# Two transformer layers with differential attention, gated convolution and MLP

A Trainium2 kernel in raw Bass, and a series of changes to it. Each change is traced through the code, then its result is given.

The sync engine loads weight slabs alternately into the two halves of `w_raw`. In `split`, gpsimd turns each slab into an F32R value `w_hi` and its residual `w_lo`, and PE multiplies hi and lo parts into PSUM. `w_landed`, `w_ready` and `w_used` pass each half from load to split to matmul and back. ScalarE and VectorE empty PSUM and carry out norms, softmax, rotary embedding, convolution taps and gates, while gpsimd also does the convolution's head taps and part of the rotary step. Tensors share SBUF regions at fixed offsets, so hand-written semaphores order every reuse, and `Count` chains make an engine wait for its own earlier results.

## The inputs

The reference program's inputs, by name, type and shape:

~~~text
x: float32 [1, 512, 1024]
meta_tokens: float32 [16, 1024]
norm_mix: float32 [2, 1024]
w_in: float32 [2, 1024, 7168]
b_glu: float32 [2, 2048]
conv_w: float32 [2, 31, 1024]
conv_b: float32 [2, 1024]
conv_ln_g: float32 [2, 1024]
conv_ln_b: float32 [2, 1024]
w_pw: float32 [2, 1024, 1024]
b_pw: float32 [2, 1024]
q_norm: float32 [2, 64]
k_norm: float32 [2, 64]
lambdas: float32 [2, 4, 64]
subln: float32 [2, 128]
w_o: float32 [2, 1024, 1024]
norm_mlp: float32 [2, 1024]
w_up: float32 [2, 1024, 4096]
w_down: float32 [2, 4096, 1024]
~~~

## The kernel

This version passes the check below. Parts that the changes do not touch are left out, as marked.

~~~python
import math
from contextlib import ExitStack
import numpy as np
import concourse.bass as bass
from concourse import mybir
ACT = mybir.ActivationFunctionType
ALU = mybir.AluOpType
AX_X = mybir.AxisListType.X
F32 = mybir.dt.float32
F32R = mybir.dt.float32r
BF16 = mybir.dt.bfloat16
I32 = mybir.dt.int32
ds = bass.ds
P = 128
LAYERS = 2
D = 1024
NT = D // P
SEQ = 512
META = 16
T = META + SEQ
TAPS = 31
PAD = TAPS - 1
HEADS = 8
HD = 64
NORM_EPS = 1e-6
SUBLN_EPS = 1e-5
SCALE = HD ** -0.5
MASKED = -1e30
ROPE_THETA = 10000.0
TOK = [(0, META)] + [(META + P * i, P) for i in range(SEQ // P)]
NTOK = len(TOK)
SLAB = NT * 2 * P
N_GLU, N_QKV, N_GATE, N_PW, N_O, N_MLP = 8, 12, 8, 4, 4, 32
S_QKV = N_GLU
S_GATE = S_QKV + N_QKV
S_PW = S_GATE + N_GATE
S_O = S_PW + N_PW
S_MLP = S_O + N_O
SLABS = S_MLP + N_MLP
MLP_ORDER = [("up", 0), ("up", 1), ("down", 0), ("up", 2), ("down", 1), ("up", 3), ("down", 2), ("down", 3)]
A_GLU, A_GATE, A_PW, A_O, A_MLP = 0, 16, 32, 40, 48
A_TILES = A_MLP + 64
V_NMIX, V_NMLP, V_BA, V_BG, V_CB, V_LNG, V_LNB, V_BPW, V_SUB, V_CW = 0, 8, 16, 24, 32, 40, 48, 56, 64, 65
V_N = V_CW + NT * TAPS
R_COS, R_SIN, R_QN, R_KN, R_LAM = 0, NTOK * HD, 2 * NTOK * HD, 2 * NTOK * HD + HD, 2 * NTOK * HD + 2 * HD
R_N = R_LAM + 4 * HD
WIDTH = [META + P * i for i in range(NTOK)]
E_OFF = [1344, 1200, 928, 528, 0]
E_N = 1360
S_AT = {4: (0, 0), 3: (1, 0), 2: (2, 0), 1: (2, 272), 0: (2, 432)}
S_TAIL = (2, 416)
FRONT = 512
GROUPS = [[2, 1, 0, "tail"], [4], [3]]
EARLY = 11
EARLY_TILES = 6
LATE = [(ch, k) for ch in range(NT) for k in range(EARLY if ch < EARLY_TILES else 0, TAPS)]
HEAD_TAPS = range(PAD - META + 1, TAPS)
BLOCK = {(4, 1): 0, (4, 2): 1, (4, 3): 2, (4, 4): 3, (3, 1): 4, (3, 2): 5, (3, 3): 6, (1, 1): 7,
         (2, 1): 8, (2, 2): 9, (0, 0): 10, (1, 0): 11, (2, 0): 12, (3, 0): 13, (4, 0): 14}
ROUNDS = [[(4, 1), (4, 2), (4, 3), (4, 4)], [(3, 1), (3, 2), (3, 3), (1, 1)], [(2, 1), (2, 2), (0, 0)],
          [(1, 0), (2, 0), (3, 0), (4, 0)]]
class Count:
    def __init__(self, eng, sem):
        self.eng, self.sem, self.n, self.off = eng, sem, 0, None
    def value(self, back=0):
        return self.n - back if self.off is None else self.off + (self.n - back)
    def mark(self, ins):
        ins.then_inc(self.sem, 1)
        self.n += 1
    def link(self, ins, back=0):
        self.mark(ins)
        if self.off is not None or self.n > back:
            self.eng.wait_ge(self.sem, self.value(back))
    def enter(self, i, per, first=0):
        self.start, self.per, self.off = self.n, per, (i - first) * per
    def leave(self, turns):
        assert self.n - self.start == self.per, (self.n - self.start, self.per)
        self.n, self.off = self.start + turns * self.per, None
def announce(eng, ins, sem, value):
    ins.then_inc(sem, 1)
    eng.wait_ge(sem, value)
# ... lines 82 to 91 left out
def span(layer):
    return (0, T, 2) if layer < LAYERS - 1 else (META, SEQ, 1)
def q_tiles(layer):
    return range(NTOK) if layer < LAYERS - 1 else range(1, NTOK)
def b_tiles(layer):
    return [("v", t) for t in range(NTOK)] + [("q", t) for t in q_tiles(layer)] + [("k", t) for t in range(NTOK)]
def b_before(layer, pair):
    per = [len(b_tiles(l)) for l in range(LAYERS)]
    return 4 * sum(per[:layer]) + pair * per[layer]
def b_of(layer, what):
    return NTOK if what == "v" else NTOK + len(q_tiles(layer)) + (NTOK if what == "k" else 0)
EARLY_GATES = 8
# ... lines 104 to 144 left out
ROUND = transpose_rounds()
def build(nc, x_t, w_slabs, pvecs, rows_in, ident_in, mask_in, identb_in, out, h_spill):
    ctx = ExitStack()
    with ctx:
        sem = lambda name: ctx.enter_context(nc.semaphore(name))
        base = -(-nc.sbuf_base // 64) * 64
        def region(size):
            nonlocal base
            at, base = base, base + -(-size // 32) * 32
            return at
        def at(name, shape, dt, offset):
            return nc.alloc_sbuf_tensor_at(name, shape, dt, offset=offset)
        ROW = T * 4
        r_a, r_u, r_x, r_o = region(NT * ROW), region(2 * NT * ROW), region(NT * (T + PAD) * 4), region(NT * ROW)
        r_p, r_w = region(4 * NT * ROW), region(6 * SLAB * 4)
        h = at("h", [P, NT, T], F32, r_a)
        conv = at("conv", [P, NT, T], F32, r_a)
# ... lines 162 to 177 left out
        raw = at("raw", [P, 2, NTOK, 2 * P], F32, c); c += 2 * NTOK * 2 * P * 4
        assert EARLY_GATES * ROW <= c - r_p
        qk = at("qk", [P, 2, 2, 2, T], F32R, c); c += 8 * ROW
        v_sb = at("v_sb", [P, 2, NTOK, 2 * P], F32, c); c += 2 * NTOK * 2 * P * 4
        e = at("e", [P, 2, E_N], F32, c); c += 2 * E_N * 4
        a_t = at("a_t", [P, 15, P], F32, c); c += 15 * P * 4
        es_eps = at("es_eps", [P, 2, 8], F32, c); c += 2 * 8 * 4
        q_new = at("q_new", [P, 4 * NTOK], F32, c); c += -(-4 * NTOK * 4 // 32) * 32
        squares = at("squares", [P, 4, HD], F32, c); c += 4 * HD * 4
        assert c <= r_w
        sg = at("sg", [P, 2 * NT, T], F32, r_p)
        cact = at("cact", [P, 2, NT, T], F32R, r_p + 2 * NT * ROW)
        ln_sum, ln_mean, ln_rs, ln_t = (at(x, [P, T], F32, r_x + k * ROW) for k, x in enumerate(["ln_sum", "ln_mean", "ln_rs", "ln_t"]))
        g_tmp = at("g_tmp", [P, 2, T], F32, r_x + 4 * ROW)
        m_tmp = at("m_tmp", [P, 2, T], F32, r_x + 6 * ROW)
        u2 = at("u2", [P, 2, NT, T], F32R, r_p)
        hid_b = at("hid_b", [P, 2, NT, T], F32R, r_p + 2 * NT * ROW)
        hid = [u, hid_b]
        w_raw = at("w_raw", [P, 2, SLAB], F32, r_w)
        w_hi = at("w_hi", [P, 2, SLAB], F32R, r_w + 2 * SLAB * 4)
        w_lo = at("w_lo", [P, 2, SLAB], F32R, r_w + 4 * SLAB * 4)
        def small(name, shape, dt=F32):
            n = int(np.prod(shape[1:])) * (2 if dt == BF16 else 4)
            return at(name, shape, dt, region(n))
        r_inv = small("r_inv", [P, T])
        y = small("y", [P, NTOK, P])
        r_inv2 = small("r_inv2", [P, T])
        pvec = small("pvec", [P, V_N])
        ident = small("ident", [P, P])
        ones = small("ones", [P, P])
        maskb = small("maskb", [P, P], BF16)
        identb = small("identb", [P, P], BF16)
        tick = small("tick", [P, 1])
        lam = small("lam", [P, 4])
        sub_g = small("sub_g", [P, 1])
        ms_t = small("ms_t", [P, 8])
        rs_t = small("rs_t", [P, 8])
        eps_t = small("eps_t", [P, 8])
        ssq = small("ssq", [P, 2, 4 * NTOK])
        q_scale = small("q_scale", [P, NTOK, 4])
        nw_a = small("nw_a", [P, 20])
        nw_v = small("nw_v", [P, 20])
        nw_y = small("nw_y", [P, 20])
        mx = small("mx", [P, 2, 6])
        nb = small("nb", [P, 2, 6])
        es = small("es", [P, 2, 6])
        er = small("er", [P, 2, 6])
        osq = small("osq", [P, 6])
        assert base <= nc.sbuf_usable_end, (base, nc.sbuf_usable_end)
        psum = ctx.enter_context(nc.psum_tensor("psum", [P, 8, 512], F32))
        S_BANK, T_BANK, CONV_BANK = 2, 5, 7
        ST_BANK = (4, 7)
        SUM_BANK, SUM_COL = 6, 304
        in_landed = sem("in_landed")
        h_landed = [sem(f"h_landed{k}") for k in range(4)]
        pv_landed, rows_landed = sem("pv_landed"), sem("rows_landed")
        w_landed = [sem("w_landed0"), sem("w_landed1")]
        spilled, reloaded, stored = sem("spilled"), sem("reloaded"), sem("stored")
        w_ready, w_used = sem("w_ready"), sem("w_used")
        a_full, b_full, s_full, t_full = (sem(x) for x in ("a_full", "b_full", "s_full", "t_full"))
        st_full = sem("st_full")
        a_free, b_free, t_free = ([sem(f"{x}{k}") for k in range(2)] for x in ("a_free", "b_free", "t_free"))
        const_ready = sem("const_ready")
        h_new = sem("h_new")
        u_hi, u_ready = sem("u_hi"), sem("u_ready")
        ms_ready, sqrt_ready = sem("ms_ready"), sem("sqrt_ready")
        ln_ready = sem("ln_ready")
        glu_sig, glu_out = sem("glu_sig"), sem("glu_out")
        conv_head, centred, squared, sq_used = (sem(x) for x in ("conv_head", "centred", "squared", "sq_used"))
        var_ready, dev_ready = sem("var_ready"), sem("dev_ready")
        silu_in, silu_hi, cact_ready = sem("silu_in"), sem("silu_hi"), sem("cact_ready")
        roped, raw_clear, turned = sem("roped"), sem("raw_clear"), sem("turned")
        qk_hi = sem("qk_hi")
        max_ready, exp_done, p_ready = sem("max_ready"), sem("exp_done"), sem("p_ready")
        o_sq = sem("o_sq")
        lam_in, lam_exp = sem("lam_in"), sem("lam_exp")
        gate_out = sem("gate_out")
        m_in, m_hi, m_ready = sem("m_in"), sem("m_hi"), sem("m_ready")
# ... lines 256 to 258 left out
        def mid4(ap, n):
            return ap.rearrange("p t (o d) -> p t o d", o=1).to_broadcast([P, ap.shape[1], n, ap.shape[2]])
        def a_ps(layer, slot, full=False):
            lo, n, k = (0, T, 2) if full else span(layer)
            return psum[:, 2 * slot:2 * slot + k, 0:n // k]
        def row(ap, layer, full=False):
            lo, n, k = (0, T, 2) if full else span(layer)
            return ap[:, lo:lo + n].rearrange("p (a b) -> p a b", a=k)
        def rown(ap, i, layer, full=False):
            lo, n, k = (0, T, 2) if full else span(layer)
            return ap[:, ds(i, 1), lo:lo + n].rearrange("p o (a b) -> p (o a) b", a=k)
        def a_wait(eng, layer, slab, tile, k, col):
            if col == 0:
                eng.wait_ge(a_full, k + ((layer * A_TILES + tile) // 2 + 1))
            else:
                eng.wait_ge(w_used, k + (layer * SLABS + slab + 1))
        def a_read(layer, tile, k):
            return k + ((layer * A_TILES + tile) // 2 + 1)
        def b_read_wait(eng, n):
            for k in range(2):
                eng.wait_ge(b_free[k], (n + 1 - k) // 2)
        def round_wait(eng, n):
            for m in (n - 1, n):
                eng.wait_ge(t_free[m % 2], m // 2 + 1)
        def pv_read_wait(eng, layer, hh):
            n = ROUND["pv", layer, hh]
            eng.wait_ge(t_free[n % 2], n // 2 + 1)
        def last_pv(layer, hh):
            return ("pv", layer, hh - 1) if hh else ("pv", layer - 1, HEADS - 1)
        def st_ps(layer, full=False):
            lo, n, k = (0, T, 2) if full else span(layer)
            if full:
                return psum[:, SUM_BANK:SUM_BANK + k, 0:n // k]
            return psum[:, ST_BANK[0]:ST_BANK[k - 1] + 1:ST_BANK[1] - ST_BANK[0], 0:n // k]
        def conv_tap(layer, first, ch, k, begins, ends):
            w = pvec[:, ds(first * TAPS + (V_CW + ch * TAPS + k), 1)]
            x = xg[:, ds(first + ch, 1), META + k:k + T]
            done = conv[:, ds(first + ch, 1), META:T]
            acc = psum[:, CONV_BANK:CONV_BANK + 1, 0:SEQ]
            if k == 0:
                return nc.vector.tensor_scalar(acc, x, w, pvec[:, ds(first + (V_CB + ch), 1)], ALU.mult, ALU.add)
            return nc.vector.scalar_tensor_tensor(out=done if ends else acc, in0=x, scalar=w, in1=done if begins else acc, op0=ALU.mult, op1=ALU.add)
        def late_taps(chain, layer):
            for ch, k in LATE:
                chain.link(conv_tap(layer, 0, ch, k, k == EARLY and ch < EARLY_TILES, k == TAPS - 1))
                yield
        @block.sync
        def _(sp):
            n = LAYERS * SLABS // 2
            slabs = w_slabs.rearrange("(i b) p c -> b i p c", b=2)
            for k, landed in enumerate(h_landed):
                if k == 1:
                    sp.dma_start(w_raw[:, 0, :], slabs[0, 0]).then_inc(w_landed[0], 16)
                sp.dma_start(h[:, 2 * k:2 * k + 2, :], x_t[:, 2 * k:2 * k + 2, :]).then_inc(landed, 16)
            for dst, src in ((ident, ident_in), (maskb, mask_in), (identb, identb_in)):
                sp.dma_start(dst[:], src).then_inc(in_landed, 16)
            sp.dma_start(w_raw[:, 1, :], slabs[1, 0]).then_inc(w_landed[1], 16)
            with sp.Fori(1, n) as i:
                for b in range(2):
                    sp.wait_ge(w_ready, 2 * i + (b - 1))
                    sp.dma_start(w_raw[:, b, :], slabs[b, ds(i, 1)].rearrange("o p c -> p (o c)")).then_inc(w_landed[b], 16)
            for i in range(NT):
                sp.wait_ge(h_new, (LAYERS - 1) * NT + i + 1)
                sp.dma_start(out[:, i, :], h[:, i, META:T]).then_inc(stored, 16)
            sp.wait_ge(stored, 16 * NT)
        @block.gpsimd
        def _(pool):
            chain = Count(pool, p_chain)
            def split(b, nth, first=False):
                pool.wait_ge(w_landed[b], 16 * nth + 16)
                if not first:
                    pool.wait_ge(w_used, 2 * nth + (b - 1))
                nc.gpsimd.tensor_tensor(tick[:], ones[:, 0:1], ones[:, 0:1], ALU.mult)
                chain.link(nc.gpsimd.tensor_scalar(w_hi[:, b, :], w_raw[:, b, :], 1.0, 1.0, ALU.mult, ALU.mult))
                for c in range(0, SLAB, SLAB // 4):
                    last = nc.gpsimd.tensor_tensor(w_lo[:, b, c:c + SLAB // 4], w_raw[:, b, c:c + SLAB // 4], w_hi[:, b, c:c + SLAB // 4], ALU.subtract)
                last.then_inc(w_ready, 1)
            def splits(first, last):
                with pool.Fori(0, last - first) as i:
                    chain.enter(i, 2)
                    for b in range(2):
                        split(b, i + first)
                chain.leave(last - first)
            def head_taps(layer):
                if 0 not in q_tiles(layer):
                    return
                pool.wait_ge(glu_out, (layer + 1) * NT)
                taps = pvec[:, V_CW:V_CW + NT * TAPS].rearrange("p (c k) -> p c k", k=TAPS)
                bias = pvec[:, V_CB:V_CB + NT].rearrange("p (c o) -> p c o", o=1)
                acc = conv[:, :, 0:META]
                for k in HEAD_TAPS:
                    w, x = taps[:, :, k:k + 1].to_broadcast([P, NT, META]), xg[:, :, k:k + META]
                    if k == HEAD_TAPS[0]:
                        chain.link(nc.gpsimd.tensor_tensor(acc, x, w, ALU.mult))
                        chain.link(nc.gpsimd.tensor_tensor(acc, acc, bias.to_broadcast([P, NT, META]), ALU.add))
                    else:
                        chain.link(nc.gpsimd.tensor_tensor(tap[:], x, w, ALU.mult))
                        ins = nc.gpsimd.tensor_tensor(acc, acc, tap[:], ALU.add)
                        if k == TAPS - 1:
                            announce(pool, ins, conv_head, 1)
                        else:
                            chain.link(ins)
                    yield
            def turn(layer, pair, x):
                b_read_wait(pool, b_before(layer, pair) + b_of(layer, "qk"[x]))
                nth = (layer * 4 + pair) * 2 + x
                if nth:
                    pool.wait_ge(roped, nth)
                x4 = raw[:, x].rearrange("p t (g d) -> p t g d", d=HD)
                t4 = rtmp[:].rearrange("p t (g d) -> p t g d", d=HD)
                H2 = HD // 2
                nc.gpsimd.tensor_tensor(t4[:, :, :, 0:H2], x4[:, :, :, H2:HD], mid4(tabs[:, x, 1, :, 0:H2], 4), ALU.mult)
                nc.gpsimd.tensor_tensor(t4[:, :, :, H2:HD], x4[:, :, :, 0:H2], mid4(tabs[:, x, 1, :, H2:HD], 4), ALU.mult).then_inc(turned, 1)
            pool.wait_ge(const_ready, 1)
            for b in range(2):
                split(b, 0, first=True)
            done = 1
            for layer in range(LAYERS):
                s0 = layer * SLABS + S_QKV
                splits(done, s0 // 2)
                split(0, s0 // 2)
                split(1, s0 // 2)
                taps = head_taps(layer)
                for s in range(s0 + 2, s0 + N_QKV + 2):
                    pair, x = (s - 2 - s0) // 3, (s - 2 - s0) % 3 - 1
                    for _ in range(2):
                        next(taps, None)
                    if x >= 0:
                        turn(layer, pair, x)
                    split(s % 2, s // 2)
                for _ in taps:
                    pass
                done = (s0 + N_QKV + 2) // 2
            splits(done, LAYERS * SLABS // 2)
        @block.tensor
        def _(pe):
            def a_tile(layer, slot, b, col, src, full=False, waits=None, blocks=range(NT)):
                lo, n, k = (0, T, 2) if full else span(layer)
                n //= k
                for kc in blocks:
                    if waits:
                        pe.wait_ge(waits[0], waits[1] + kc + 1)
                    cut = slice(kc * 2 * P + col * P, kc * 2 * P + col * P + P)
                    for m, (w, part) in enumerate([(w_hi, 0), (w_hi, 1), (w_lo, 0)]):
                        for j in range(k):
                            at0 = lo + j * n
                            last = nc.tensor.matmul(psum[:, 2 * slot + j, 0:n], w[:, b, cut], src[:, part, kc, at0:at0 + n],
                                                    start=(kc == 0 and m == 0), stop=(kc == NT - 1 and m == 2))
                return last
            def a_slabs(layer, slab, tile, n_turns, src, ready, full=False, hook=None):
                s0, n0 = layer * SLABS + slab, layer * A_TILES + tile
                def body(i, hook=None):
                    for b in range(2):
                        pe.wait_ge(w_ready, i * 2 + (s0 + b + 1))
                        for col in range(2):
                            third = full and isinstance(i, int) and b == 1 and col == 0
# ... lines 415 to 426 left out
            def partition_sums(layer, ready, value, src, full=False, cols=False):
# ... lines 428 to 430 left out
                for j in range(k):
                    last = nc.tensor.matmul(psum[:, SUM_BANK + j if full else ST_BANK[j], 0:n], ones[:], src[:, lo + j * n:lo + j * n + n], start=True, stop=True)
                if cols:
                    for t, (t0, tn) in enumerate(TOK):
                        last = nc.tensor.matmul(psum[0:tn, SUM_BANK, SUM_COL + 2 * t:SUM_COL + 2 * t + 2], src[:, t0:t0 + tn], ones[:, 0:2], start=True, stop=True)
                last.then_inc(st_full, 1)
            def b_tile(layer, n, b, t, half):
# ... lines 438 to 440 left out
                for kc in range(NT) if half is None else range(half * NT // 2, (half + 1) * NT // 2):
                    for m, (part, w) in enumerate([(0, w_hi), (1, w_hi), (0, w_lo)]):
                        last = nc.tensor.matmul(psum[0:tn, n % 2, 0:2 * P], u[:, part, kc, t0:t0 + tn], w[:, b, kc * 2 * P:(kc + 1) * 2 * P],
                                                start=(kc == 0 and m == 0), stop=(kc == NT - 1 and m == 2))
                if half != 0:
                    last.then_inc(w_used if t == NTOK - 1 else b_full, 1)
            def t_round(name):
                n = ROUND[name]
                if n >= 2:
                    pe.wait_ge(t_free[n % 2], n // 2)
                return T_BANK + n % 2
            def scores(layer, hh, c):
                done = (layer * HEADS + hh) * 2 + c
                round_wait(pe, ROUND["k", layer, hh // 2, hh % 2])
                rows64 = slice(HD * c, HD * c + HD)
# ... lines 456 to 463 left out
                for n, group in enumerate(GROUPS):
                    if done:
                        pe.wait_ge(exp_done, 3 * (done - 1) + n + 1)
                    for i in group:
                        if i == "tail":
# ... lines 469 to 521 left out
            def early_gate(layer, k, part):
                slab, n = layer * SLABS + S_GATE + k // 2, layer * A_TILES + A_GATE + k
                if part == 0:
                    if k % 2 == 0:
                        pe.wait_ge(w_ready, slab + 1)
                    if k:
                        pe.wait_ge(a_free[(k - 1) % 2], (n - 1) // 2 + 1)
# ... lines 529 to 535 left out
            for layer in range(LAYERS):
# ... lines 537 to 540 left out
                for stage in range(5):
                    tiles, n = b_tiles(layer), b_before(layer, stage)
                    for step, x, *c in schedule(layer, stage):
                        if step == "tile":
                            what, t = tiles[x]
                            slab = layer * SLABS + S_QKV + 3 * stage + "vqk".index(what)
                            pe.wait_ge(w_ready, slab + 1)
                            b_tile(layer, n + x, slab % 2, t, c[0])
                        elif step == "gate":
# ... lines 550 to 563 left out
                def last_y():
                    pe.wait_ge(centred, layer * NT + 1)
                    y_transposes(layer, HEADS - 1)
# ... lines 567 to 579 left out
        def _(act):
            chain = Count(act, a_chain)
            link = chain.link
            def norm_tile(i, k, par, layer, gain, dst, full=False):
# ... lines 584 to 586 left out
                nc.scalar.activation(sq[:, par, lo:lo + n],
                                     h[:, ds(i, 1), lo:lo + n].rearrange("p o n -> p (o n)"), ACT.Square)
                nc.scalar.mul(dst[:, 0, ds(i, 1), lo:lo + n].rearrange("p o n -> p (o n)"),
                              h[:, ds(i, 1), lo:lo + n].rearrange("p o n -> p (o n)"), pvec[:, ds(gain + i, 1)]).then_inc(u_hi, 1)
            def b_evict(layer, pair, j, what, t):
# ... lines 592 to 596 left out
                else:
                    act.wait_ge(b_full, n + 1 - (layer * N_QKV + 3 * pair + "vqk".index(what)))
                if what == "v":
                    if pair == 0 and t == 0:
                        act.wait_ge(raw_clear, layer + 1)
                    if t == 0 and (layer or pair > 1):
                        before = ("pv", layer, 2 * pair - 3) if pair > 1 else ("pv", layer - 1, HEADS - 1)
                        act.wait_ge(t_full, ROUND[before] + 1)
                        if pair > 1 and 0 in q_tiles(layer):
                            act.wait_ge(t_full, ROUND["o0", layer, 2 * pair - 3] + 1)
                    nc.scalar.mul(v_sb[0:tn, pair % 2, t, :], psum[0:tn, n % 2, 0:2 * P], rs_t[0:tn, t:t + 1]).then_inc(b_free[n % 2], 1)
                else:
                    x = "qk".index(what)
                    if pair:
                        act.wait_ge(t_full, ROUND["k", layer, pair - 1, 1] + 1)
                    nc.scalar.copy(raw[0:tn, x, t, :], psum[0:tn, n % 2, 0:2 * P])
                    act.wait_ge(b_free[(n - 1) % 2], (n - 1) // 2 + 1)
                    for g in range(4):
                        last = nc.scalar.activation(squares[0:tn, g, :], psum[0:tn, n % 2, g * HD:(g + 1) * HD], ACT.Square, accum_out=ssq[0:tn, x, 4 * t + g:4 * t + g + 1])
                    last.then_inc(b_free[n % 2], 1)
            def exps(layer, hh, c):
                g = (layer * HEADS + hh) * 2 + c
                act.wait_ge(max_ready, 2 * g + 1)
                if c == 0 and hh:
                    act.wait_ge(t_full, ROUND["p", layer, hh - 1, 3] + 1)
                x = hh % 2 * 2 + c
                for group in GROUPS:
                    if group == [3]:
                        act.wait_ge(max_ready, 2 * g + 2)
                    for i in group:
                        if i == "tail":
                            bank, at0 = S_TAIL
                            ins = nc.scalar.activation(e[:, c, E_OFF[4] + FRONT:E_OFF[4] + T], psum[:, S_BANK + bank, at0:at0 + T - FRONT], ACT.Exp,
                                                       bias=nb[:, c, 4:5], scale=q_scale[:, 4, x:x + 1], accum_out=es[:, c, 5:6])
                        elif i in q_tiles(layer):
                            tn, w = TOK[i][1], min(WIDTH[i], FRONT)
                            bank, at0 = S_AT[i]
                            ins = nc.scalar.activation(e[0:tn, c, E_OFF[i]:E_OFF[i] + w], psum[0:tn, S_BANK + bank, at0:at0 + w], ACT.Exp,
                                                       bias=nb[0:tn, c, i:i + 1], scale=q_scale[0:tn, i, x:x + 1], accum_out=es[0:tn, c, i:i + 1])
                    ins.then_inc(exp_done, 1)
            def at_evict(layer, hh, half):
# ... lines 638 to 642 left out
                for r in (2 * half, 2 * half + 1):
# ... lines 644 to 646 left out
                    b0 = BLOCK[ROUNDS[r][0]]
                    last = nc.scalar.copy(a_t[0:kn, b0:b0 + k, :], psum[0:kn, T_BANK + n % 2, 0:k * P].rearrange("p (a b) -> p a b", a=k))
                    if r == 2 and 0 in q_tiles(layer):
                        last = nc.scalar.copy(a_t[0:META, BLOCK[0, 0], 0:META], psum[0:META, T_BANK + n % 2, 2 * P:2 * P + META])
                    last.then_inc(t_free[n % 2], 1)
            def o_squares(layer, hh):
# ... lines 653 to 658 left out
                if 0 in q_tiles(layer):
                    n = ROUND["o0", layer, hh]
                    act.wait_ge(t_full, n + 1)
                    link(nc.scalar.activation(y[0:META, 0, :], psum[0:META, T_BANK + n % 2, 0:P], ACT.Square, accum_out=osq[0:META, 0:1]))
                    nc.scalar.copy(y[0:META, 0, :], psum[0:META, T_BANK + n % 2, 0:P]).then_inc(t_free[n % 2], 1)
                for i in range(1, NTOK):
                    last = nc.scalar.activation(y[:, i, :], psum[:, T_BANK + pv % 2, (i - 1) * P:i * P], ACT.Square, accum_out=osq[:, i:i + 1])
                last.then_inc(o_sq, 1)
            def y_evict(layer, hh):
# ... lines 668 to 670 left out
                act.wait_ge(t_full, n + 1)
                nc.scalar.mul(o_t[:, hh, META:T], psum[:, T_BANK + n % 2, :], sub_g[:, 0:1]).then_inc(t_free[n % 2], 1)
                if 0 in q_tiles(layer):
                    n = ROUND["y0", layer, hh]
                    act.wait_ge(t_full, n + 1)
                    nc.scalar.mul(o_t[:, hh, 0:META], psum[:, T_BANK + n % 2, 0:META], sub_g[:, 0:1]).then_inc(t_free[n % 2], 1)
            def qk_evict(layer, pair, name, head):
                x = "qk".index(name)
                if head == 0:
                    n = ROUND["meta", layer, pair]
                    act.wait_ge(t_full, n + 1)
                    x0 = 0 if 0 in q_tiles(layer) else 1
                    nc.scalar.copy(qk[:, x0:2, :, 0, 0:META], psum[:, T_BANK + n % 2, 2 * x0 * META:4 * META].rearrange("p (x h m) -> p x h m", x=2 - x0, h=2)).then_inc(qk_hi, 1)
                for hh in range(2) if head is None else [head]:
                    n = ROUND[name, layer, pair, hh]
                    act.wait_ge(t_full, n + 1)
                    nc.scalar.copy(qk[:, x, hh, 0, META:T], psum[:, T_BANK + n % 2, :]).then_inc(qk_hi, 1)
            act.wait_ge(const_ready, 1)
            for layer in range(LAYERS):
# ... lines 690 to 720 left out
                def gate_sigmoid(first, last):
                    for k in range(first, last):
                        act.wait_ge(a_free[k % 2], a_read(layer, A_GATE, k // 2))
                        nc.scalar.activation(sg[:, k, lo:lo + n], sg[:, k, lo:lo + n], ACT.Sigmoid).then_inc(gate_out, 1)
# ... lines 725 to 734 left out
                for i in range(NT):
                    act.wait_ge(silu_in, layer * NT + i + 1)
                    link(nc.scalar.activation(conv[:, i, lo:lo + n], conv[:, i, lo:lo + n], ACT.Silu,
                                              bias=pvec[:, V_LNB + i:V_LNB + i + 1], scale=pvec[:, V_LNG + i:V_LNG + i + 1]))
                    nc.scalar.copy(cact[:, 0, i, lo:lo + n], conv[:, i, lo:lo + n]).then_inc(silu_hi, 1)
                gate_sigmoid(EARLY_GATES + 4, 2 * NT)
                act.wait_ge(cact_ready, (layer + 1) * NT)
                act.dma_start(h[:], h_spill if layer else x_t).then_inc(reloaded, 16)
                with act.Fori(0, NT // 2) as i:
                    for j in range(2):
                        act.wait_ge(m_in, i * 2 + (layer * NT + j + 1))
                        nc.scalar.copy(u[:, 0, ds(i * 2 + j, 1), lo:lo + n].rearrange("p o n -> p (o n)"), m_tmp[:, j, lo:lo + n]).then_inc(m_hi, 1)
                k0 = (layer * 2 + 1) * NT
                with act.Fori(0, NT // 2) as i:
# ... lines 749 to 776 left out
        def _(dve):
            chain = Count(dve, v_chain)
            link = chain.link
            V = nc.vector
            def norm_tile(i, k, par, layer, gain, dst, full=False):
                lo, n, _ = (0, T, 2) if full else span(layer)
                dve.wait_ge(u_hi, k + 1)
                link(V.tensor_tensor(sumsq[:, lo:lo + n], sumsq[:, lo:lo + n], sq[:, par, lo:lo + n], ALU.add))
                announce(dve, V.scalar_tensor_tensor(out=dst[:, 1, ds(i, 1), lo:lo + n], in0=h[:, ds(i, 1), lo:lo + n],
                                              scalar=pvec[:, ds(gain + i, 1)], in1=dst[:, 0, ds(i, 1), lo:lo + n],
                                              op0=ALU.mult, op1=ALU.subtract), u_ready, k + 1)
            def newton(y_, v_, t_):
                link(V.tensor_tensor(t_, y_, y_, ALU.mult))
                link(V.scalar_tensor_tensor(out=t_, in0=t_, scalar=-0.5, in1=v_, op0=ALU.mult, op1=ALU.mult))
                link(V.scalar_tensor_tensor(out=y_, in0=t_, scalar=1.5, in1=y_, op0=ALU.add, op1=ALU.mult))
            def rsqrt(n):
                v_, y_, t_ = nw_v[:, 0:n], nw_y[:, 0:n], nw_a[:, 0:n]
                link(V.tensor_scalar(t_.bitcast(I32), v_.bitcast(I32), 1, None, ALU.logical_shift_right))
                link(V.tensor_scalar(y_.bitcast(I32), t_.bitcast(I32), -1.0, float(0x5f3759df), ALU.mult, ALU.add))
                for _ in range(3):
                    newton(y_, v_, t_)
            def rope_stats(layer, pair, x):
                b_read_wait(dve, b_before(layer, pair) + b_of(layer, "qk"[x]))
                link(V.scalar_tensor_tensor(out=nw_v[:].rearrange("p (t g) -> p t g", g=4), in0=ssq[:, x, :].rearrange("p (t g) -> p t g", g=4), scalar=1.0 / HD,
                                            in1=eps_t[:, 0:NTOK].rearrange("p (t o) -> p t o", o=1).to_broadcast([P, NTOK, 4]), op0=ALU.mult, op1=ALU.add))
                rsqrt(4 * NTOK)
                if x == 0:
                    link(V.tensor_scalar(q_new[:], nw_y[:], SCALE, None, ALU.mult))
            def rope(layer, pair, x):
                nth = (layer * 4 + pair) * 2 + x
                if x == 0:
                    chain.mark(V.tensor_copy(q_scale[:].rearrange("p t g -> p (t g)"), q_new[:]))
                dve.wait_ge(turned, nth + 1)
                x4 = raw[:, x].rearrange("p t (g d) -> p t g d", d=HD)
                link(V.tensor_tensor(x4, x4, mid4(tabs[:, x, 0], 4), ALU.mult))
                if x == 0:
                    announce(dve, V.tensor_tensor(raw[:, x], raw[:, x], rtmp[:], ALU.add), roped, nth + 1)
                else:
                    link(V.tensor_tensor(raw[:, x], raw[:, x], rtmp[:], ALU.add))
                    r3 = raw[:, x].rearrange("p t (g d) -> p (t g) d", d=HD)
                    announce(dve, V.tensor_tensor(r3, r3, bcast(nw_y[:], HD), ALU.mult), roped, nth + 1)
            def bcast(ap, n):
                return ap.rearrange("p (g o) -> p g o", o=1).to_broadcast([P, ap.shape[1], n])
            def mid(ap, n):
                return ap.rearrange("p (o d) -> p o d", o=1).to_broadcast([P, n, ap.shape[1]])
# ... lines 822 to 829 left out
            def silu_lo(layer, i):
                lo, n, _ = span(layer)
                dve.wait_ge(silu_hi, layer * NT + i + 1)
                V.tensor_tensor(cact[:, 1, i, lo:lo + n], conv[:, i, lo:lo + n], cact[:, 0, i, lo:lo + n], ALU.subtract).then_inc(cact_ready, 1)
# ... lines 834 to 873 left out
            def subln_stats(layer, hh):
                g = layer * HEADS + hh
                dve.wait_ge(o_sq, g + 1)
                link(V.scalar_tensor_tensor(out=nw_v[:, 0:NTOK], in0=osq[:, 0:NTOK], scalar=1.0 / P, in1=es_eps[:, hh % 2, 0:NTOK], op0=ALU.mult, op1=ALU.add))
                rsqrt(NTOK)
# ... lines 879 to 913 left out
            def gate(layer, k):
                a_wait(dve, layer, S_GATE, A_GATE, k // 2, k % 2)
                slot = 0 if k < EARLY_GATES else k % 2
                V.tensor_tensor(row(sg[:, k, :], layer), a_ps(layer, slot), row(r_inv[:], layer), ALU.mult).then_inc(a_free[k % 2], 1)
            V.memset(ones[:], 1.0).then_inc(const_ready, 1)
            for buf in (es, mx, osq, ms_t, ssq):
                link(V.memset(buf[:], 1.0))
            for layer in range(LAYERS):
# ... lines 922 to 935 left out
                def glu_body(i):
# ... lines 937 to 939 left out
                    def some_early(m):
                        for _ in range(m):
                            if early:
                                ch, k = early.pop(0)
                                link(conv_tap(layer, i * 2 - 2, ch, k, False, k == EARLY - 1))
                    for j in range(2):
# ... lines 946 to 952 left out
                        announce(dve, V.scalar_tensor_tensor(out=xg[:, ds(k, 1), PAD:PAD + T], in0=glu_a[:, j:j + 1, :], scalar=pvec[:, ds(k + V_BA, 1)],
                                                      in1=glu_s[:, j:j + 1, :], op0=ALU.add, op1=ALU.mult), glu_out, k + (layer * NT + 1))
                        some_early(6)
                glu_body(0)
                for t, (t0, tn) in enumerate(TOK):
                    link(V.tensor_scalar(ms_t[0:tn, t:t + 1], psum[0:tn, SUM_BANK, SUM_COL + 2 * t:SUM_COL + 2 * t + 1], 1.0 / D, NORM_EPS, ALU.mult, ALU.add))
                link(V.tensor_scalar(eps_t[:], ms_t[:], NORM_EPS, None, ALU.mult))
                link(V.tensor_copy(nw_v[:, 0:8], ms_t[:]))
# ... lines 961 to 964 left out
                link(V.tensor_tensor(lp[:, :, 0, :], lp[:, :, 0, :], lp[:, :, 1, :], ALU.mult))
                announce(dve, V.tensor_reduce(lam[:, 0:2], lp[:, :, 0, :], AX_X, ALU.add), lam_in, layer + 1)
                link(V.tensor_scalar(sub_g[:], pvec[:, V_SUB:V_SUB + 1], 1.0 - lam_init, None, ALU.mult))
                H2 = HD // 2
# ... lines 969 to 982 left out
                link(V.tensor_tensor(lam[:, 2:3], lam[:, 1:2], lam[:, 0:1], ALU.subtract))
                link(V.tensor_scalar(lam[:, 3:4], lam[:, 2:3], -lam_init, None, ALU.add))
                taps = late_taps(chain, layer)
                def some_taps(m):
                    for _ in range(m):
                        next(taps, None)
                def ln_sums():
                    dve.wait_ge(conv_head, 1)
                    link(V.tensor_tensor(ln_sum[:, lo:lo + n], conv[:, 0, lo:lo + n], conv[:, 1, lo:lo + n], ALU.add))
                    for i in range(2, NT):
                        ins = V.tensor_tensor(ln_sum[:, lo:lo + n], ln_sum[:, lo:lo + n], conv[:, i, lo:lo + n], ALU.add)
                        if i == NT - 1:
                            announce(dve, ins, ln_ready, layer + 1)
                        else:
                            link(ins)
                for stage in range(5):
                    h0, h1 = 2 * stage - 2, 2 * stage - 1
                    last = stage == 4
                    if stage == 0:
                        some_taps(34)
                        rope_stats(layer, 0, 0)
                        rope(layer, 0, 0)
                        some_taps(16)
                        continue
                    rope_stats(layer, stage - 1, 1)
                    rope(layer, stage - 1, 1)
                    if last:
                        gate(layer, 0)
                    if stage > 1:
                        subln(layer, h0 - 1)
                    qk_evict(layer, stage - 1, "q")
                    if last:
                        gate(layer, 1)
                    else:
                        some_taps(5)
                    qk_evict(layer, stage - 1, "k", 0)
                    some_taps(8 if last else 7)
                    maxima(layer, h0, 0)
                    qk_evict(layer, stage - 1, "k", 1)
# ... lines 1022 to 1045 left out
                    else:
                        some_taps(5)
                        maxima(layer, h1, 0)
                        some_taps(10)
                        rope_stats(layer, stage, 0)
                        maxima(layer, h1, 1)
                        subln_stats(layer, h0)
# ... lines 1053 to 1066 left out
                dve.wait_ge(st_full, layer * 4 + 3)
                announce(dve, V.tensor_scalar(row(ln_mean[:], layer), st_ps(layer), 1.0 / D, NORM_EPS, ALU.mult, ALU.add), var_ready, layer + 1)
                dve.wait_ge(dev_ready, layer + 1)
                link(V.reciprocal(ln_rs[:, lo:lo + n], ln_t[:, lo:lo + n]))
# ... lines 1071 to 1095 left out
                def o_body(i):
                    for j in range(2):
                        ch = i * 2 + j
                        a_wait(dve, layer, S_O, A_O, i, j)
                        announce(dve, V.tensor_tensor(rown(h, ch, layer), a_ps(layer, j), rown(h, ch, layer), ALU.add), a_free[j], a_read(layer, A_O, i))
                        norm_tile(ch, ch + (layer * 2 + 1) * NT, j, layer, V_NMLP, u2)
# ... lines 1102 to 1105 left out
                        def up_body(i):
                            for j in range(2):
                                ch = i * 2 + j
                                dve.wait_ge(hid_hi, ch + (r0 + 1))
                                link(V.tensor_tensor(relu2[:, lo:lo + n], relu[:, j, lo:lo + n], relu[:, j, lo:lo + n], ALU.mult))
                                announce(dve, V.tensor_tensor(hid[g % 2][:, 1, ds(ch, 1), lo:lo + n].rearrange("p o n -> p (o n)"), relu2[:, lo:lo + n],
                                                       hid[g % 2][:, 0, ds(ch, 1), lo:lo + n].rearrange("p o n -> p (o n)"), ALU.subtract), hid_ready, ch + (r0 + 1))
# ... lines 1113 to 1135 left out
def kernel(**inputs):
# ... lines 1137 to 1141 left out
    def slabs(w):
        return w.reshape(NT, P, -1, 2 * P).transpose(2, 1, 0, 3).reshape(-1, P, SLAB)
    def pairs(w):
        return w.reshape(D, 2, NT, P).transpose(0, 2, 1, 3).reshape(D, -1)
# ... lines 1146 to 1157 left out
    def col(v):
        return v.reshape(-1, P).T
# ... lines 1160 to 1171 left out
    rep = lambda v: np.tile(v.reshape(1, -1), (P, 1))
# ... lines 1173 to 1177 left out
    for name, a in [("x_t", x_t), ("w_slabs", w_slabs), ("pvecs", pvecs), ("rows", rows), ("ident", ident), ("mask", mask), ("identb", ident.astype(ml_dtypes.bfloat16))]:
        arrays[name] = np.ascontiguousarray(a)
        args.append(nc.dram_tensor(name, arrays[name].shape, mybir.dt.from_np(arrays[name].dtype), kind="ExternalInput").ap())
    out = nc.dram_tensor("out", (P, NT, SEQ), F32, kind="ExternalOutput").ap()
    spill = nc.dram_tensor("h_spill", (P, NT, T), F32, kind="Internal").ap()
# ... lines 1183 to 1186 left out
~~~

## The check

Each version is built for the chip and then run in the instruction-level simulator with its race detector on. The run must end, and the outputs must be finite and agree with the reference within bounds. A version can fail by a data race (a PSUM bank conflict among them), a semaphore race, a deadlock, NaN or inf, wrong values, a read of memory that it has not written, or a refusal by the build. The simulator fills memory that was never written with NaN and refuses most reads of bytes that still belong to an earlier tile.

## Change 1, to the kernel above

This one passes the check and is taken as given; a later change starts from it.

~~~diff
--- before.py
+++ after.py
@@ -208,6 +208,8 @@
         maskb = small("maskb", [P, P], BF16)
         identb = small("identb", [P, P], BF16)
         tick = small("tick", [P, 1])
+        added_tick = at("added_tick", [P, LAYERS * N_QKV], F32, c); c += LAYERS * N_QKV * 4
+        assert c <= r_w
         lam = small("lam", [P, 4])
         sub_g = small("sub_g", [P, 1])
         ms_t = small("ms_t", [P, 8])
~~~

## Change 2, to the kernel above

~~~diff
--- before.py
+++ after.py
@@ -196,6 +196,7 @@
         w_raw = at("w_raw", [P, 2, SLAB], F32, r_w)
         w_hi = at("w_hi", [P, 2, SLAB], F32R, r_w + 2 * SLAB * 4)
         w_lo = at("w_lo", [P, 2, SLAB], F32R, r_w + 4 * SLAB * 4)
+        w_sum = at("w_sum", [P, 2, SLAB], F32, r_w + 4 * SLAB * 4)
         def small(name, shape, dt=F32):
             n = int(np.prod(shape[1:])) * (2 if dt == BF16 else 4)
             return at(name, shape, dt, region(n))
@@ -234,6 +235,7 @@
         w_landed = [sem("w_landed0"), sem("w_landed1")]
         spilled, reloaded, stored = sem("spilled"), sem("reloaded"), sem("stored")
         w_ready, w_used = sem("w_ready"), sem("w_used")
+        w_high, w_added = sem("w_high"), sem("w_added")
         a_full, b_full, s_full, t_full = (sem(x) for x in ("a_full", "b_full", "s_full", "t_full"))
         st_full = sem("st_full")
         a_free, b_free, t_free = ([sem(f"{x}{k}") for k in range(2)] for x in ("a_free", "b_free", "t_free"))
@@ -333,6 +335,12 @@
                 for c in range(0, SLAB, SLAB // 4):
                     last = nc.gpsimd.tensor_tensor(w_lo[:, b, c:c + SLAB // 4], w_raw[:, b, c:c + SLAB // 4], w_hi[:, b, c:c + SLAB // 4], ALU.subtract)
                 last.then_inc(w_ready, 1)
+            def add_raw(s, done):
+                pool.wait_ge(w_high, done)
+                pool.dma_start(w_sum[:, s % 2, :], w_slabs[s], accum_op=ALU.add).then_inc(w_added, 16)
+            def added(done):
+                pool.wait_ge(w_added, 16 * done)
+                nc.gpsimd.tensor_tensor(tick[:], ones[:, 0:1], ones[:, 0:1], ALU.mult).then_inc(w_ready, 1)
             def splits(first, last):
                 with pool.Fori(0, last - first) as i:
                     chain.enter(i, 2)
@@ -385,7 +393,9 @@
                         next(taps, None)
                     if x >= 0:
                         turn(layer, pair, x)
-                    split(s % 2, s // 2)
+                    nth = layer * N_QKV + s - 1 - s0
+                    add_raw(s, nth)
+                    added(nth)
                 for _ in taps:
                     pass
                 done = (s0 + N_QKV + 2) // 2
@@ -614,6 +624,13 @@
                     for g in range(4):
                         last = nc.scalar.activation(squares[0:tn, g, :], psum[0:tn, n % 2, g * HD:(g + 1) * HD], ACT.Square, accum_out=ssq[0:tn, x, 4 * t + g:4 * t + g + 1])
                     last.then_inc(b_free[n % 2], 1)
+                if t == NTOK - 1:
+                    w_high_part(layer, s + 2)
+            def w_high_part(layer, s):
+                b = s % 2
+                act.wait_ge(w_landed[b], 16 * (s // 2) + 16)
+                nc.scalar.copy(w_hi[:, b, :], w_raw[:, b, :])
+                nc.scalar.mul(w_lo[:, b, :], w_raw[:, b, :], -1.0).then_inc(w_high, 1)
             def exps(layer, hh, c):
                 g = (layer * HEADS + hh) * 2 + c
                 act.wait_ge(max_ready, 2 * g + 1)
~~~

For twelve slabs per layer the change has ScalarE write `w_hi` and a negated `w_lo`, and a gpsimd DMA add `w_slabs` through `w_sum`, a separate F32 tensor at the offset of `w_lo`. Two things are to be checked: whether the bytes accumulated through `w_sum` are valid F32R operands when PE reads `w_lo`, and whether successive writes of `tick` in `added` are ordered by a wait.

`add_raw` issues `pool.dma_start(w_sum[:, s % 2, :], w_slabs[s], accum_op=ALU.add)`. The Trainium skill's page on DMA says that an accumulate reads its destination and writes it later. Source and destination are both F32, so no conversion to F32R takes place, although PE reads the same bytes as the F32R tensor `w_lo`. The bytes that the DMA reads were written by `nc.scalar.mul(w_lo[:, b, :], w_raw[:, b, :], -1.0)`. `w_high` orders that write first, but the bytes belong to `w_lo` and nothing has written `w_sum`. The simulator refuses the read. Ownership is a rule of the simulator; on a chip the DMA would find ScalarE's values.

`added` writes `tick[:]` each time. In layer 0 the 16 head taps, two per slab, put a `chain.link` wait between ticks up to the eighth. Between the eighth and the ninth no wait covers the eighth, which is a second fault. The first DMA, with `done` 1 for slab 10, comes long before the ninth tick, so the refused read of `w_sum` is met first.

Verdict: it reads memory that it has not written, or goes out of bounds.

Result: the version read memory that it had not written, or went out of bounds.

~~~text
RuntimeError: Attempt to read data for sbuf tensor w_sum_87 (id: 44) accessed memory that's potentially conflicting with
  - w_lo_86 (line 156, 
~~~

## Change 3, to the kernel above

This one passes the check and is taken as given; a later change starts from it.

~~~diff
--- before.py
+++ after.py
@@ -234,6 +234,7 @@
         w_landed = [sem("w_landed0"), sem("w_landed1")]
         spilled, reloaded, stored = sem("spilled"), sem("reloaded"), sem("stored")
         w_ready, w_used = sem("w_ready"), sem("w_used")
+        w_high, w_added = sem("w_high"), sem("w_added")
         a_full, b_full, s_full, t_full = (sem(x) for x in ("a_full", "b_full", "s_full", "t_full"))
         st_full = sem("st_full")
         a_free, b_free, t_free = ([sem(f"{x}{k}") for k in range(2)] for x in ("a_free", "b_free", "t_free"))
~~~

## Change 4, on top of change 3

~~~diff
--- before.py
+++ after.py
@@ -334,6 +334,12 @@
                 for c in range(0, SLAB, SLAB // 4):
                     last = nc.gpsimd.tensor_tensor(w_lo[:, b, c:c + SLAB // 4], w_raw[:, b, c:c + SLAB // 4], w_hi[:, b, c:c + SLAB // 4], ALU.subtract)
                 last.then_inc(w_ready, 1)
+            def add_raw(s, done):
+                pool.wait_ge(w_high, done)
+                pool.dma_start(w_lo[:, s % 2, :], w_slabs[s], accum_op=ALU.add).then_inc(w_added, 16)
+            def added(done):
+                pool.wait_ge(w_added, 16 * done)
+                nc.gpsimd.tensor_tensor(tick[:], ones[:, 0:1], ones[:, 0:1], ALU.mult).then_inc(w_ready, 1)
             def splits(first, last):
                 with pool.Fori(0, last - first) as i:
                     chain.enter(i, 2)
@@ -386,7 +392,9 @@
                         next(taps, None)
                     if x >= 0:
                         turn(layer, pair, x)
-                    split(s % 2, s // 2)
+                    nth = layer * N_QKV + s - 1 - s0
+                    add_raw(s, nth)
+                    added(nth)
                 for _ in taps:
                     pass
                 done = (s0 + N_QKV + 2) // 2
@@ -615,6 +623,13 @@
                     for g in range(4):
                         last = nc.scalar.activation(squares[0:tn, g, :], psum[0:tn, n % 2, g * HD:(g + 1) * HD], ACT.Square, accum_out=ssq[0:tn, x, 4 * t + g:4 * t + g + 1])
                     last.then_inc(b_free[n % 2], 1)
+                if t == NTOK - 1:
+                    w_high_part(layer, s + 2)
+            def w_high_part(layer, s):
+                b = s % 2
+                act.wait_ge(w_landed[b], 16 * (s // 2) + 16)
+                nc.scalar.copy(w_hi[:, b, :], w_raw[:, b, :])
+                nc.scalar.mul(w_lo[:, b, :], w_raw[:, b, :], -1.0).then_inc(w_high, 1)
             def exps(layer, hh, c):
                 g = (layer * HEADS + hh) * 2 + c
                 act.wait_ge(max_ready, 2 * g + 1)
~~~

For twelve slabs per layer the change replaces `split` with ScalarE writes of `w_hi` and negated `w_lo`, followed by a gpsimd DMA that adds `w_slabs` into `w_lo`. Two things are to be checked: whether each write of `tick` in `added` is ordered after the preceding one, and whether the accumulating DMA from F32 `w_slabs` leaves correctly rounded F32R values in `w_lo`.

In layer 0 `s0` is 8 and `HEAD_TAPS` is `range(15, 31)`, 16 taps taken two per slab. Taps with their Pool waits therefore run ahead of the ticks with `done` 1 to 8, and each of those waits covers the tick before. At `done` 9 no tap is left. `turn` waits for `roped` 5, which rests on `turned` 5, raised by the `turn` issued before tick 8. `add_raw` waits for `w_high` 9, which follows slab 16; its `b_tile` needs `w_ready` 17, given by tick 7. `w_added` 144 counts a DMA. None of these shows tick 8 complete, so two writes of the same `tick[:]` are unordered.

The Trainium skill's GPSIMD page has each core work through its own partitions in turn, and both writes store 1.0, so a chip would not be harmed.

`w_lo` holds the F32R value of `-w_raw`. The DMA adds F32 `w_slabs[s]`, and an F32R destination is cast on a gpsimd DMA, so the residual is valid. The race on `tick` decides.

Verdict: it fails with a data race.

Result: the version failed with a data race.

~~~text
RaceCondition: Single-core race (core 0)
WRITE(tick_95) without proper synchronization with prior op WRITE(tick_95) which is Pool instruction #123, but this WRITE is only synchronized with Pool instructions through #121.
Prior Instruction I-361 :  PL TensorTensor wait:S[w_added]>=128 out=[dt.float32@tick_95_set:[[1, 128], [1, 1]]] in=[dt.float32@ones_92_set:[[128, 128], [1, 1]], dt.float32@ones_92_set:[[128, 128], [1, 1]]] op=AluOpType.mult  update:S[w_ready]++1
Current Instruction I-370 :  PL TensorTensor wait:S[w_added]>=144 out=[dt.float32@tick_95_set:[[1, 128], [1, 1]]] in=[dt.float32@ones_92_set:[[128, 128], [1, 1]], dt.float32@ones_92_set:[[128, 128], [1, 1]]] op=AluOpType.mult  update:S[w_ready]++1
~~~

## Change 5, on top of change 1

~~~diff
--- before.py
+++ after.py
@@ -236,6 +236,7 @@
         w_landed = [sem("w_landed0"), sem("w_landed1")]
         spilled, reloaded, stored = sem("spilled"), sem("reloaded"), sem("stored")
         w_ready, w_used = sem("w_ready"), sem("w_used")
+        w_high, w_added = sem("w_high"), sem("w_added")
         a_full, b_full, s_full, t_full = (sem(x) for x in ("a_full", "b_full", "s_full", "t_full"))
         st_full = sem("st_full")
         a_free, b_free, t_free = ([sem(f"{x}{k}") for k in range(2)] for x in ("a_free", "b_free", "t_free"))
@@ -335,6 +336,12 @@
                 for c in range(0, SLAB, SLAB // 4):
                     last = nc.gpsimd.tensor_tensor(w_lo[:, b, c:c + SLAB // 4], w_raw[:, b, c:c + SLAB // 4], w_hi[:, b, c:c + SLAB // 4], ALU.subtract)
                 last.then_inc(w_ready, 1)
+            def add_raw(s, done):
+                pool.wait_ge(w_high, done)
+                pool.dma_start(w_lo[:, s % 2, :], w_slabs[s], accum_op=ALU.add).then_inc(w_added, 16)
+            def added(done):
+                pool.wait_ge(w_added, 16 * done)
+                nc.gpsimd.tensor_tensor(added_tick[:, done - 1:done], ones[:, 0:1], ones[:, 0:1], ALU.mult).then_inc(w_ready, 1)
             def splits(first, last):
                 with pool.Fori(0, last - first) as i:
                     chain.enter(i, 2)
@@ -387,7 +394,9 @@
                         next(taps, None)
                     if x >= 0:
                         turn(layer, pair, x)
-                    split(s % 2, s // 2)
+                    nth = layer * N_QKV + s - 1 - s0
+                    add_raw(s, nth)
+                    added(nth)
                 for _ in taps:
                     pass
                 done = (s0 + N_QKV + 2) // 2
@@ -616,6 +625,13 @@
                     for g in range(4):
                         last = nc.scalar.activation(squares[0:tn, g, :], psum[0:tn, n % 2, g * HD:(g + 1) * HD], ACT.Square, accum_out=ssq[0:tn, x, 4 * t + g:4 * t + g + 1])
                     last.then_inc(b_free[n % 2], 1)
+                if t == NTOK - 1:
+                    w_high_part(layer, s + 2)
+            def w_high_part(layer, s):
+                b = s % 2
+                act.wait_ge(w_landed[b], 16 * (s // 2) + 16)
+                nc.scalar.copy(w_hi[:, b, :], w_raw[:, b, :])
+                nc.scalar.mul(w_lo[:, b, :], w_raw[:, b, :], -1.0).then_inc(w_high, 1)
             def exps(layer, hh, c):
                 g = (layer * HEADS + hh) * 2 + c
                 act.wait_ge(max_ready, 2 * g + 1)
~~~

The change replaces twelve `split` calls per layer with ScalarE writes and an accumulating DMA into `w_lo`, and signals `w_ready` from a write to a separate `added_tick` column. Two things are to be checked: whether each `added_tick` write is ordered against accesses to buffers sharing its bytes, such as `cact` and `hid_b`, and whether the DMA leaves valid F32R residuals in `w_lo`.

`done` runs from 1 to 24 and each tick writes its own column, so ticks never overlap. `raw` to `squares` take 57120 bytes, so `added_tick` lies in the upper half of `r_p`, with `cact` and `hid_b`. Layer 0's twelve ticks bring `w_ready` to 22. PE waits for these counts at `b_tile` and `early_gate` steps of its stage loop. The writes of `cact` sit in the silu stage, behind VectorE's `dve.wait_ge(st_full, layer * 4 + 3)` on PE's layer-norm sums, and `hid_b` follows in the MLP. In layer 1 the first tick needs `w_high` 13, which follows an eviction of layer 1. PE's matmuls complete in program order, so its reads of `hid_b` are over.

Once it has evicted the last tile that PE made from the half's old slab, ScalarE writes F32R `w_hi` and the F32R negation in `w_lo`, then raises `w_high`. The DMA adds the same slab, `w_slabs[s]`. The Trainium skill's DMA page allows accumulate and cast on gpsimd and says that an F32R destination always casts. `added` waits for the full `16 * done` before the next DMA, and PE reads only after `w_ready`. The residual is `w_raw` minus `w_hi`, as `split` computes it.

Verdict: it passes the check.

Result: the version passed the check.
